# A change to a kernel

A Trainium2 kernel in Tile. Each change is traced through the code before it is run; then its result is given, and at the end why.

## The reference

~~~python
import numpy as np
def setup_inputs():
    batch, seq_len, vocab = 8, 1024, 8192
    logits = np.random.randn(batch, seq_len, vocab).astype(np.float32)
    labels = np.random.randint(0, vocab, (batch, seq_len)).astype(np.int32)
    return {
        "logits": logits,
        "labels": labels,
    }
def reference(logits: np.ndarray, labels: np.ndarray) -> np.ndarray:
    logits_max = np.max(logits, axis=-1, keepdims=True)
    exp_logits = np.exp(logits - logits_max)
    softmax = exp_logits / np.sum(exp_logits, axis=-1, keepdims=True)
    batch, seq_len, vocab = logits.shape
    one_hot = np.zeros_like(logits)
    batch_idx = np.arange(batch)[:, None]
    seq_idx = np.arange(seq_len)[None, :]
    one_hot[batch_idx, seq_idx, labels] = 1.0
    return (softmax - one_hot).astype(np.float32)
import numpy as _np_drawn
_drawn = setup_inputs
def setup_inputs():
    _np_drawn.random.seed(115843249)
    return _drawn()
~~~

## The kernel

This version passes the check below.

~~~python
from contextlib import ExitStack
import concourse.bass as bass
import concourse.tile as tile
from concourse import mybir
from concourse._compat import with_exitstack
P = 128
G = 2
SLOTS = 3
LOADS = "rwrrrrrhhhhhhhhhhhhhhhhhhhhrrrrr"
STORES = "rrrrhhhhhhhhhhhhhhhhhhhhrrrrrrwr"
@with_exitstack
def kernel_body(
    ctx: ExitStack,
    tc: tile.TileContext,
    logits: bass.AP,
    labels: bass.AP,
    out: bass.AP,
):
    nc = tc.nc
    fp32 = mybir.dt.float32
    i32 = mybir.dt.int32
    i16 = mybir.dt.int16
    Act = mybir.ActivationFunctionType
    Alu = mybir.AluOpType
    x_nv = logits.flatten_outer_dims()
    o_nv = out.flatten_outer_dims()
    N, V = x_nv.shape
    T = N // P
    B = T // G
    lab_bp = labels.rearrange("a b -> (a b)").rearrange("(b q) -> b q", q=G * P)
    x_b = x_nv.rearrange("(b p j) v -> b p j v", p=P, j=G)
    o_b = o_nv.rearrange("(b p j) v -> b p j v", p=P, j=G)
    const = ctx.enter_context(tc.tile_pool(name="const", bufs=1))
    psum = ctx.enter_context(tc.tile_pool(name="psum", bufs=1, space=bass.MemoryType.PSUM))
    X = const.tile([P, SLOTS, G, V], fp32)
    lab_raw = const.tile([B, G * P], labels.dtype)
    lab_f = const.tile([B, G, P], fp32)
    ident = const.tile([B, B], fp32)
    lab = const.tile([P, G, B], fp32)
    m, s, r = (const.tile([P, T], fp32, name=n) for n in ("m", "s", "r"))
    iota = psum.tile([P, V], i16)
    lab_ps = iota[:].bitcast(fp32)[:, :T].rearrange("p (j b) -> p j b", j=G)
    with tc.tile_critical():
        sem = tc.alloc_semaphore
        got = [[sem(f"got{i}{q}") for q in range(2)] for i in range(SLOTS)]
        put = [[sem(f"put{i}{q}") for q in range(2)] for i in range(SLOTS)]
        lab_got, dve, act, pe, pool = (sem(n) for n in ("lab_got", "dve", "act", "pe", "pool"))
        count = {}
        def run(engine, waits, counter, method, **operands):
            waits = list(dict.fromkeys(waits))
            for w in waits[:-1]:
                engine.wait_ge(*w)
            instruction = getattr(engine, method)(**operands)
            for w in waits[-1:]:
                instruction._wait_ge(*w)
            step = 16 if method == "dma_start" else 1
            instruction.then_inc(counter, step)
            count[counter.name] = count.get(counter.name, 0) + step
            return counter, count[counter.name]
        w_raw = run(nc.scalar, [], lab_got, "dma_start", out=lab_raw[:], in_=lab_bp)
        w = run(nc.gpsimd, [], pool, "memset", ap=ident[:], constant=0.0)
        w_ident = run(
            nc.gpsimd, [w], pool, "affine_select",
            out=ident[:], in_=ident[:], compare_op=Alu.not_equal, fill=1.0,
            base=0, pattern=[[-1, B]], channel_multiplier=1,
        )
        made = X[:, SLOTS - 1, G - 1, :].bitcast(i16)[:, :V]
        w_made = run(
            nc.gpsimd, [], pool, "iota", out=made, pattern=[[1, V]], base=0, channel_multiplier=0
        )
        step = mybir.dt.size(labels.dtype) // 4
        lab32 = lab_raw[:].bitcast(i32).rearrange("b (p j s) -> b j p s", j=G, s=step)
        w_lab = run(nc.vector, [w_raw], dve, "tensor_copy", out=lab_f[:], in_=lab32[:, :, :, 0])
        for j in range(G):
            w = run(
                nc.tensor, [w_ident, w_lab], pe, "transpose",
                out=lab_ps[:, j, :], in_=lab_f[:, j, :], identity=ident[:],
            )
        w_turned = run(nc.vector, [w], dve, "tensor_copy", out=lab[:], in_=lab_ps)
        w_iota = run(
            nc.vector, [w_turned, w_made], dve, "tensor_scalar",
            out=iota[:].bitcast(i32), in0=made.bitcast(i32), scalar1=0, scalar2=None, op0=Alu.bitwise_or,
        )
        every, rows = slice(0, P), slice(0, G)
        PIECES = {
            "r": [(every, slice(j, j + 1)) for j in range(G)],
            "h": [(slice(i, P, 2), rows) for i in range(2)],
            "w": [(every, rows)],
        }
        def meets(a, b):
            sets = [[set(range(*d.indices(n))) for d, n in zip(p, (P, G))] for p in (a, b)]
            return all(x & y for x, y in zip(*sets))
        loaded, stored, finished = {}, {}, []
        last_made = [((every, slice(G - 1, G)), w_iota)]
        def load(b):
            loaded[b] = []
            before = stored.get(b - SLOTS, last_made if b == SLOTS - 1 else [])
            for q, piece in enumerate(PIECES[LOADS[b]]):
                ps, js = piece
                free = [w for other, w in before if meets(piece, other)]
                w = run(
                    nc.sync, free, got[b % SLOTS][q], "dma_start",
                    out=X[ps, b % SLOTS, js, :], in_=x_b[b, ps, js, :],
                )
                loaded[b].append((piece, w))
        def store(t):
            b, j = divmod(t, G)
            stored.setdefault(b, [])
            for q, piece in enumerate(PIECES[STORES[b]]):
                ps, js = piece
                if js.stop != j + 1:
                    continue
                w = run(
                    nc.scalar, [finished[t]], put[b % SLOTS][q], "dma_start",
                    out=o_b[b, ps, js, :], in_=X[ps, b % SLOTS, js, :],
                )
                stored[b].append((piece, w))
        def row(t):
            return X[:, t // G % SLOTS, t % G, :]
        def row_max(t):
            b, j = divmod(t, G)
            arrived = [w for piece, w in loaded[b] if meets(piece, (every, slice(j, j + 1)))]
            return run(
                nc.vector, arrived, dve, "tensor_reduce",
                out=m[:, t : t + 1], in_=row(t), axis=mybir.AxisListType.X, op=Alu.max, negate=True,
            )
        load(0)
        w_max = row_max(0)
        for t in range(T):
            x = row(t)
            label = lab[:, t % G, t // G : t // G + 1]
            w = run(
                nc.scalar, [w_max], act, "activation",
                out=x, in_=x, func=Act.Exp, bias=m[:, t : t + 1], scale=1.0, accum_out=s[:, t : t + 1],
            )
            w_sum = run(nc.vector, [w], dve, "reciprocal", out=r[:, t : t + 1], in_=s[:, t : t + 1])
            if t + 1 < T:
                if (t + 1) % G == 0:
                    load((t + 1) // G)
                w_max = row_max(t + 1)
            if t > 0:
                store(t - 1)
            n = 1 if t + 1 < T else 2
            cols = [slice(i * V // n, (i + 1) * V // n) for i in range(n)]
            scaled = [
                run(
                    nc.scalar, [w_sum], act, "activation",
                    out=x[:, c], in_=x[:, c], func=Act.Copy, bias=0.0, scale=r[:, t : t + 1],
                )
                for c in cols
            ]
            for c, w in zip(cols, scaled):
                w = run(
                    nc.vector, [w], dve, "scalar_tensor_tensor",
                    out=x[:, c], in0=iota[:, c], scalar=label, in1=x[:, c],
                    op0=Alu.is_equal, op1=Alu.subtract, reverse1=True,
                )
            finished.append(w)
        store(T - 1)
        for b in range(B - SLOTS, B):
            for _, w in stored[b]:
                nc.scalar.wait_ge(*w)
_INS = ['logits', 'labels']
_OUTS = [((8, 1024, 8192), 'float32')]
def kernel(**inputs):
    import numpy as _np
    import concourse.bacc as _bacc
    import concourse.tile as _tile
    from concourse import mybir as _mybir
    from concourse.bass_utils import run_bass_kernel_spmd as _run
    nc = _bacc.Bacc("TRN2", target_bir_lowering=False, num_devices=1)
    arrays, args = {}, []
    for name in _INS:
        a = _np.ascontiguousarray(inputs[name])
        if a.dtype.kind in "iu":
            a = a.astype(_np.int64)
        arrays[f"in_{name}_dram"] = a
        args.append(nc.dram_tensor(f"in_{name}_dram", a.shape, _mybir.dt.from_np(a.dtype), kind="ExternalInput").ap())
    for i, (shape, dtype) in enumerate(_OUTS):
        dt = _mybir.dt.from_np(_np.dtype(dtype))
        args.append(nc.dram_tensor(f"out_{i}_dram", shape, dt, kind="ExternalOutput").ap())
    with _tile.TileContext(nc) as tc:
        kernel_body(tc, *args)
    r = _run(nc, [arrays], core_ids=[0])
    got = tuple(r.results[0][f"out_{i}_dram"] for i in range(len(_OUTS)))
    return got[0]
~~~

## The check

Each version is built for the chip and then run in the instruction-level simulator with its race detector on. The run must end, and the outputs must be finite and agree with the reference within bounds. A version can fail by a data race, a semaphore race, a deadlock, NaN or inf, wrong values, a read of memory that it has not written, or a refusal by the build. The simulator fills memory that was never written with NaN and refuses most reads of bytes that still belong to an earlier tile. Tile gives a tile its slot at its first write; tiles of one tag take their slots in the order in which the code first writes them, while other ready work may be reordered; a deadlock over slots is found when the kernel is built. The race detector takes semaphore waits and drains, with what follows from them, as order. Queue order serves between TensorE's matmuls and transposes, except in the row-tile case below; on another engine it does not order a compute instruction's write after an earlier compute instruction's read, whatever the distance. It also counts as data races, when nothing orders them, two engines on one PSUM bank and 32-partition quadrant, reads included; two matmuls from different row tiles of one tiling mode into one bank and quadrant; and two Pool instructions in which different Q7 cores both read or both write the same 16 partitions, the cores being counted from each operand's start partition. A wait on an engine's compute instruction covers its earlier compute instructions. Most reads of SBUF or PSUM bytes last written under another tensor's name are refused, padding included.

## Change 1, to the kernel above

~~~diff
--- before.py
+++ after.py
@@ -6,8 +6,9 @@
 P = 128
 G = 2
 SLOTS = 3
-LOADS = "rwrrrrrhhhhhhhhhhhhhhhhhhhhrrrrr"
-STORES = "rrrrhhhhhhhhhhhhhhhhhhhhrrrrrrwr"
+POOL_COLS = 2048
+LOADS = "rwwrrrrhhhhhhhhhhhhhhhhhhhhhwwrr"
+STORES = "rrhrwhhhhhhhhhhhhhhhhhhhhwrrrrrr"
 @with_exitstack
 def kernel_body(
     ctx: ExitStack,
@@ -40,10 +41,13 @@
     m, s, r = (const.tile([P, T], fp32, name=n) for n in ("m", "s", "r"))
     iota = psum.tile([P, V], i16)
     lab_ps = iota[:].bitcast(fp32)[:, :T].rearrange("p (j b) -> p j b", j=G)
+    pool_iota = const.tile([P, POOL_COLS], i16)
+    one_hot = const.tile([P, POOL_COLS], mybir.dt.bfloat16)
     with tc.tile_critical():
         sem = tc.alloc_semaphore
         got = [[sem(f"got{i}{q}") for q in range(2)] for i in range(SLOTS)]
         put = [[sem(f"put{i}{q}") for q in range(2)] for i in range(SLOTS)]
+        done = [sem(f"done{i}") for i in range(SLOTS * G)]
         lab_got, dve, act, pe, pool = (sem(n) for n in ("lab_got", "dve", "act", "pe", "pool"))
         count = {}
         def run(engine, waits, counter, method, **operands):
@@ -67,6 +71,10 @@
         made = X[:, SLOTS - 1, G - 1, :].bitcast(i16)[:, :V]
         w_made = run(
             nc.gpsimd, [], pool, "iota", out=made, pattern=[[1, V]], base=0, channel_multiplier=0
+        )
+        run(
+            nc.gpsimd, [], pool, "iota",
+            out=pool_iota[:], pattern=[[1, POOL_COLS]], base=0, channel_multiplier=0,
         )
         step = mybir.dt.size(labels.dtype) // 4
         lab32 = lab_raw[:].bitcast(i32).rearrange("b (p j s) -> b j p s", j=G, s=step)
@@ -134,6 +142,10 @@
                 out=x, in_=x, func=Act.Exp, bias=m[:, t : t + 1], scale=1.0, accum_out=s[:, t : t + 1],
             )
             w_sum = run(nc.vector, [w], dve, "reciprocal", out=r[:, t : t + 1], in_=s[:, t : t + 1])
+            run(
+                nc.gpsimd, [w_turned] if t == 0 else [], pool, "tensor_scalar",
+                out=one_hot[:], in0=pool_iota[:], scalar1=label, scalar2=None, op0=Alu.is_equal,
+            )
             if t + 1 < T:
                 if (t + 1) % G == 0:
                     load((t + 1) // G)
@@ -149,9 +161,15 @@
                 )
                 for c in cols
             ]
+            c = slice(0, POOL_COLS)
+            run(
+                nc.gpsimd, [scaled[0]], done[t % (SLOTS * G)], "tensor_tensor",
+                out=x[:, c], in0=x[:, c], in1=one_hot[:], op=Alu.subtract,
+            )
             for c, w in zip(cols, scaled):
+                c = slice(max(c.start, POOL_COLS), c.stop)
                 w = run(
-                    nc.vector, [w], dve, "scalar_tensor_tensor",
+                    nc.vector, [w], done[t % (SLOTS * G)] if c.stop == V else dve, "scalar_tensor_tensor",
                     out=x[:, c], in0=iota[:, c], scalar=label, in1=x[:, c],
                     op0=Alu.is_equal, op1=Alu.subtract, reverse1=True,
                 )
~~~

### Trace

1. The hunks in order.
- Adds `POOL_COLS = 2048`; new `LOADS` and `STORES` strings, indexed by b = 0..31 (T = 64, B = 32).
- Adds SBUF tiles `pool_iota` [128, 2048] i16 and `one_hot` [128, 2048] bf16.
- Adds six semaphores `done0`..`done5`.
- Adds a GpSimd `iota` into `pool_iota`, no waits, increments `pool`.
- Adds per t a GpSimd `tensor_scalar`: reads `pool_iota` and `label`, writes `one_hot`, waits `w_turned` at t = 0 only, increments `pool`.
- Adds per t a GpSimd `tensor_tensor` on `x[:, 0:2048]` and `one_hot`, waiting on `scaled[0]`, incrementing `done[t % 6]`.
- Narrows the Vector `scalar_tensor_tensor` to start at column 2048; the piece with `c.stop == V` increments `done[t % 6]` instead of `dve`.

2. String lengths. `LOADS`: "rwwrrrr" is 7, the h run is 21, "wwrr" is 4, total 32. `STORES`: "rrhrw" is 5, the h run is 20, "wrrrrrr" is 7, total 32. Every index b up to 31 has a letter in `PIECES`.

3. SBUF space in bytes per partition. `X` 3·2·8192·4 = 196608. `lab_raw` 256·8 = 2048. `lab_f` 1024. `ident` 128. `lab` 256. `m`, `s`, `r` 768. The old sum is 200832. New: 4096 + 4096 = 8192, giving 209024. The Trainium skill, "SBUF — State Buffer", gives about 208 KiB usable, which is 212992 bytes. The margin is about 3,800 bytes, and every tile size is a multiple of 128 bytes. It fits.

4. Operand legality. The new GpSimd operands `pool_iota`, `one_hot`, `lab` and `X` are all in SBUF; the PSUM tile `iota` stays with Vector only. Values 0..2047 in i16 and 0/1 in bf16 are exact. Whether the builder accepts an i16 input with an fp32 pointer scalar on GpSimd, or fp32 minus bf16, the Trainium skill does not say; the verdict does not rest on it. All operands start at partition 0 and span 128 partitions, so core k meets only its own partitions.

5. Column cover. For t < 63, `cols` is [0:8192]; Vector takes 2048:8192 and GpSimd 0:2048, disjoint. For t = 63, `cols` is [0:4096, 4096:8192]; Vector takes 2048:4096 (counter `dve`) and 4096:8192 (counter `done3`). GpSimd waits on `scaled[0]`, which covers 0:4096 and so its own columns. A label of 2048 or more gives an all-zero `one_hot`. The arithmetic matches the reference.

6. Does the store wait for both halves? At t = 0 the code first counts the GpSimd increment (`done0` = 1), then the Vector one (`done0` = 2), and `finished[0]` is (`done0`, 2). Two increments exist in that round, so 2 needs both. At t = 6 `finished[6]` is (`done0`, 4). Can increments of t = 6 meet the wait for 2? Row 6 is b = 3, slot 0; `load(3)` is "r" and its piece j = 0 waits on the store of row 0 (`STORES[0]` = "r"), which waited for `done0` ≥ 2. The rounds stay apart. At t = 63, `done3` reaches 22, and the wait on Vector's second piece covers its first.

7. Stores of kind "h" and "w" cover both rows but wait on `finished[t]` of the odd row alone. Before the change that was the cumulative `dve` count. For b = 2 ("h"): `store(4)` skips, since `js.stop` = 2 ≠ 1; `store(5)` waits (`done5`, 2). That value needs GpSimd's and Vector's instructions of t = 5. The check says a wait on an engine's compute instruction covers its earlier compute instructions, so both engines' row-4 writes are covered. This closes, if both increments are credited to the wait.

8. `made` and slot 2. `LOADS[2]` is now "w": the single piece meets `last_made`, so `free` is [`w_iota`], and the load into slot 2 waits until Vector has read `made`. `w_made` is taken before the new `iota` and keeps (`pool`, 3). `w_ident` keeps (`pool`, 2). For other b, `free` collects each stored piece that `meets` the load piece; `load(b)` runs in trip 2b−1, and the stores of b−3 were issued by trip 2b−4. Closed by `free`.

9. `pool_iota`: writer and first reader. The writer is the new `iota`, whose return value (`pool`, 4) is dropped. The reader is the `tensor_scalar` of t = 0, waiting on `w_turned` only. `w_turned` follows the transposes, which waited `w_ident` = (`pool`, 2). That covers the `memset` and `affine_select`, not the later `iota`. Is the read after write ordered by the queue? The check grants queue order to TensorE instructions, and the Trainium skill, "GPSIMD Engine Reference", says a core starts the next Pool instruction when its own share is done, with completion gating only what waits on the semaphore. Same-core accesses may be tolerated here; no wait orders the pair. This stays a possible finding.

10. `one_hot` by hand. The GpSimd queue runs: `tensor_scalar`(0) writes `one_hot`; `tensor_tensor`(0) reads it, waiting on `scaled[0]` (`act` = 2); `tensor_scalar`(1) writes it; `tensor_tensor`(1) reads it.
- Read after write, t = 0: the chain `w_max`, Exp, `w_sum`, Copy holds no wait on `pool` beyond value 3 (through `w_iota` on Vector). The write is `pool` = 5, which nothing waits for.
- Write after read, t = 1: the waits are `[w_turned] if t == 0 else []`, so the list is empty. `tensor_tensor`(0) increments `done0`; the only waiter is the Scalar queue in `store(0)`. GpSimd never waits on `done`.
- Middle trip t = 30 and last trip t = 63: the same empty list, the same single buffer, 63 such pairs in all.
The check states that, outside TensorE, queue order does not order a compute instruction's write after an earlier compute instruction's read, whatever the distance. `tensor_scalar`(1) overwrites `one_hot` with nothing ordering it after the read by `tensor_tensor`(0). This is a data race by the rule, on every schedule.

11. Remaining places. No waits were removed: Vector's piece still waits on its `w` from `scaled`. The `dve` counts are recomputed by `count`, so `w_max` and `w_sum` stay consistent with fewer increments. Deadlock: GpSimd waits only on `dve` (`w_turned`) and `act`; Scalar's `store(t - 1)` waits on GpSimd's `tensor_tensor`(t−1), which needs the Copy of t−1, earlier in Scalar's queue. No cycle forms. The label reads for t > 0 follow the wait at t = 0 on the same engine.

12. Weighing. Space fits, values are right in queue order, no cycle exists, and the two-engine increments of `done` are met only by the full even count. The write to `one_hot` at t = 1 after the read at t = 0 is unordered for certain, and it arises before or alongside the first wait on `done0`. The unwaited reads of `pool_iota` and `one_hot` at t = 0 may be reported earlier and are of the same kind. A build refusal of the mixed dtypes on GpSimd is possible but unsupported by the printed lines. The forecast is a data race on the GpSimd queue.

Verdict before the run: it fails with a data race (chance of passing: 7 in 100).

### Result

The version failed with a data race.

~~~text
RaceCondition: Single-core race (core 0)
READ(pool_iota_70) without proper synchronization with prior op WRITE(pool_iota_70) which is Pool instruction #9, but this READ is only synchronized with Pool instructions through #7.
Prior Instruction I-80 :  PL Iota out=[dt.int16@pool_iota_70_set:[[2048, 128], [1, 2048]]] pattern=[[1, 2048]] base=0 channel_multiplier=0  update:S[pool]++1
Current Instruction I-94 :  PL TensorScalarPtr wait:S[dve]>=2 out=[dt.bfloat16@one_hot_71_set:[[2048, 128], [1, 2048]]] in=[dt.int16@pool_iota_70_set:[[2048, 128], [1, 2048]], dt.float32@lab_65_set:[[64, 128], [1, 1]]] op0=AluOpType.is_equal reverse0=False op1=AluOpType.bypass reverse1=False apply_transpose=False is_tensor_scalar_addr=False is_scalar_tensor_tensor=False is_tensor_tensor_scan=False negate_second_output=False  update:S[pool]++1
~~~

## Trying a fix

Step 9 found it: I-94, the first `tensor_scalar`, waits dve>=2 (`w_turned`), covering Pool through #7 but not #9, I-80, the `iota` writing `pool_iota`. That result needs a wait. Step 10's two `one_hot` orders need waits too; `finished[t - 1]` includes the earlier read.

~~~diff
--- before.py
+++ after.py
@@ -73,5 +73,5 @@
             nc.gpsimd, [], pool, "iota", out=made, pattern=[[1, V]], base=0, channel_multiplier=0
         )
-        run(
+        w_pool_iota = run(
             nc.gpsimd, [], pool, "iota",
             out=pool_iota[:], pattern=[[1, POOL_COLS]], base=0, channel_multiplier=0,
@@ -143,6 +143,6 @@
             )
             w_sum = run(nc.vector, [w], dve, "reciprocal", out=r[:, t : t + 1], in_=s[:, t : t + 1])
-            run(
-                nc.gpsimd, [w_turned] if t == 0 else [], pool, "tensor_scalar",
+            w_hot = run(
+                nc.gpsimd, [w_turned, w_pool_iota] if t == 0 else [finished[t - 1]], pool, "tensor_scalar",
                 out=one_hot[:], in0=pool_iota[:], scalar1=label, scalar2=None, op0=Alu.is_equal,
             )
@@ -164,5 +164,5 @@
             c = slice(0, POOL_COLS)
             run(
-                nc.gpsimd, [scaled[0]], done[t % (SLOTS * G)], "tensor_tensor",
+                nc.gpsimd, [scaled[0], w_hot], done[t % (SLOTS * G)], "tensor_tensor",
                 out=x[:, c], in0=x[:, c], in1=one_hot[:], op=Alu.subtract,
             )
~~~

The first mask waits for `pool_iota`, each subtraction for its mask, and each later mask for the even `done` count, which needs both the Pool read and the Vector write. Vector never waits on these Pool instructions, so no cycle forms. The next increment of each `done` semaphore comes six rows later, after a Scalar store wait covering both earlier increments. Space and counts stay unchanged. The remaining risk is a fault hidden in the shared `done` semaphores or the new load and store pieces. Chance of passing: 89 in 100.

The patched version passed the check.

The run confirms that the patch cures the reported pair with a real completion wait, and that the shared `done` semaphores pass; it was not run on a chip. The `one_hot` hunks were never tested alone. `finished[t - 1]` also counts Vector's part, more order than the one buffer needs, and gives up building mask t beside Vector's subtraction on row t − 1. "Vector never waits on these Pool instructions" holds only for direct waits: Vector waits on Scalar's Copy, which follows store waits on `done`. No cycle forms because those waits all lead to work on earlier rows.

## Why change 1 failed

The check takes semaphore waits and drains, with what follows from them, as order, and between compute instructions queue order serves only TensorE's matmuls and transposes, except in the row-tile case. Before the change, `affine_select` obeyed this by waiting `[w]` on the `memset`.

The Trainium skill, "GPSIMD Engine Reference", describes stale reads where a different Q7 core wrote the partitions. Here each core reads its own 16, so the reported pair is not that hazard, and harm on a chip is not settled.

The trace in hindsight. The trace rested the verdict on step 10's write of `one_hot` at t = 1 after the read at t = 0, which the message does not report. Step 9 had the reported pair and the missing wait, and step 12 allowed that it could come first.

Step 9's guess, "Same-core accesses may be tolerated here", is false for this check, which refused such a pair. Step 11's "GpSimd waits only on `dve` (`w_turned`) and `act`" is false: `affine_select` waits on `pool` ≥ 1. Step 4's "the PSUM tile `iota` stays with Vector only" is also false: the TensorE transposes write its bytes through `lab_ps`; it only stays off GpSimd.

The build accepted the mixed dtypes of step 4 and the 209024 bytes of step 3. The patched version settles step 7's condition for the checker: both `done` increments are credited. That the `one_hot` pairs would be reported alone was not run.

To carry over. When work moves onto GpSimd in a hand-synchronised section, look for `run` calls whose return value is dropped, and trace each new buffer from its first write to its first read, and from each read to the next write. The detector wants a semaphore wait or a drain there, directly or through a chain, even between two compute instructions of the same queue on the same partitions, on any engine but TensorE, and on TensorE in the row-tile case.
